# A change to a kernel

A Trainium2 kernel in raw Bass. Each change is traced through the code before it is run; then its result is given, and at the end why.

## The inputs

From the reference program:

~~~python
D_MODEL = 1024
BATCH = 1
SEQ = 256
DEPTH = 1
LRU_WIDTH = 1024
LRU_BLOCKS = 16
LRU_BLOCK_W = LRU_WIDTH // LRU_BLOCKS
CONV_WIDTH = 4
LRU_C = 8.0
HEAD_DIM = 64
N_Q_HEADS = 16
N_KV_HEADS = 4
Q_PER_KV = N_Q_HEADS // N_KV_HEADS
ATTN_WIDTH = N_Q_HEADS * HEAD_DIM
KV_WIDTH = N_KV_HEADS * HEAD_DIM
WINDOW = 128
BLOCK = 128
ROPE_THETA = 10000.0
D_FF = 2816
MACARON_SCALE = 0.5
NORM_EPS = 1e-6
MASK_VALUE = -1e30
IN_WIDTH = 2 * LRU_WIDTH + ATTN_WIDTH + 2 * KV_WIDTH + 2 * D_MODEL
IN_SPLITS = (
    LRU_WIDTH,
    2 * LRU_WIDTH,
    2 * LRU_WIDTH + ATTN_WIDTH,
    2 * LRU_WIDTH + ATTN_WIDTH + KV_WIDTH,
    2 * LRU_WIDTH + ATTN_WIDTH + 2 * KV_WIDTH,
    2 * LRU_WIDTH + ATTN_WIDTH + 2 * KV_WIDTH + D_MODEL,
)
DEPTH_2 = 2
CONV_WIDTH_2 = 512
CONV_GROUPS = 8
CONV_K = 3
MLA_HEADS = 8
MLA_Q_LORA = 256
MLA_KV_LORA = 128
MLA_NOPE = 64
MLA_ROPE = 32
MLA_V = 64
MLA_QK = MLA_NOPE + MLA_ROPE
DIL_PATTERNS = ((128, 1), (512, 4), (2048, 16))
DIL_HEADS = 8
def setup_inputs(seed=0):
    out = dict(first_inputs(seed))
    for name, value in second_inputs(seed + 1).items():
        if name != "x":
            out[name + "_2"] = value
    return out
def setup_inputs(seed=0):
    import zlib
    import numpy as np
    out = dict(_drawn_inputs(seed))
    spreads = {}
    factors = {'lru_b_a': 8.0,
     'lru_b_x': 8.0,
     'attn_sinks': 2.697,
     'ffn2_post_g': 3.133,
     'norm_g_2': 4.304,
     'b_gate_2': 4.319,
     'conv_b_2': 25.754,
     'q_a_norm_g_2': 8.0,
     'kv_a_norm_g_2': 8.0,
     'mla_q_norm_g_2': 8.0,
     'mla_k_norm_g_2': 8.0,
     'dil_q_norm_g_2': 30.447,
     'dil_k_norm_g_2': 30.14}
    for name, (base, spread) in spreads.items():
        noise = np.random.default_rng([zlib.crc32(name.encode()), seed]).standard_normal(out[name].shape)
        drawn = base * np.exp(spread * noise) if base else spread * noise
        out[name] = jnp.asarray(drawn.astype(out[name].dtype))
    for name, factor in factors.items():
        out[name] = (out[name] * factor).astype(out[name].dtype)
    return out
~~~

## The kernel

This version passes the check below. Parts that the changes do not touch are left out, as marked.

~~~python
import math
from contextlib import ExitStack
import concourse.bass as bass
import numpy as np
from concourse import mybir
F32 = mybir.dt.float32
F32R = mybir.dt.float32r
ALU = mybir.AluOpType
ACT = mybir.ActivationFunctionType
AX = mybir.AxisListType
P = 128
SEQ = 256
TOK = SEQ // P
D = 1024
KD = D // P
# ... lines 16 to 24 left out
ROW = 2048
# ... lines 26 to 30 left out
Q_HEADS = 16
# ... lines 32 to 69 left out
        at, after = layer_at(layer), layer_at(layer + 1)
# ... lines 71 to 89 left out
        before = taken.setdefault(p, [])
# ... lines 91 to 98 left out
C_GAIN = C_IDENT + P
C_MASK1 = C_GAIN + KD
# ... lines 101 to 117 left out
        self.eng, self.sem, self.n = eng, sem, 0
# ... lines 119 to 139 left out
DIL_UNITS = [(0, even_odd(list(range(h, h + 4)))) for h in range(0, DIL_HEADS, 4)] + [
# ... lines 141 to 143 left out
UNITS1 = [(qt, even_odd(heads)) for qt, heads in units_two_tiles(Q_HEADS)]
UNITS1_BY_DVE = 3
UNITS_MLA = units_two_tiles(MLA_HEADS)
UNITS_LAYER = len(UNITS_MLA) + len(DIL_UNITS)
def block_program(nc, x, x_feat, weights, consts, params1, gains, lru_w, layer_params, gate_bias, out):
    ctx = ExitStack()
    with ctx:
        def sb(name, shape, dt=F32, align=32):
            return ctx.enter_context(nc.sbuf_tensor(name, shape, dt, align_bytes=align))
        def sem(name):
            return ctx.enter_context(nc.semaphore(name))
# ... lines 155 to 157 left out
        x_hi = sb("x_hi", [P, KD, SEQ], F32R, ROW)
        x_lo = sb("x_lo", [P, KD, SEQ], F32R, ROW)
        y1_hi = sb("y1_hi", [P, KD, SEQ], F32R, ROW)
        y1_lo = sb("y1_lo", [P, KD, SEQ], F32R, ROW)
        y2_hi = sb("y2_hi", [P, KD, SEQ], F32R, ROW)
        y2_lo = sb("y2_lo", [P, KD, SEQ], F32R, ROW)
# ... lines 164 to 177 left out
        first_gain = cst[:, C_GAIN:C_GAIN + KD]
# ... lines 179 to 200 left out
        lru_blocks = view(0, 2, KD, P)
        par = view(2048, N_B1)
        half_bias = view(2152, 2 * KD)
        c4 = view(2168, KD)
        soft = view(2176, 6, KD)
        sink_exp = view(2224, TOK * Q_HEADS)
        kv_tok = view(2304, TOK, 512)
        q_t = view(3328, KD, SEQ)
        k_t = view(5376, KV_HEADS // 2, SEQ)
        gate_t = view(5888, 2, TOK, D)
        xb = view(9984, KD, XB_W)
        xc = view(12064, KD, SEQ)
        lru_a = view(14112, KD, SEQ)
        lru_i = view(16160, KD, SEQ)
        lru_e = view(18208, KD, SEQ)
        q_tok = view(14112, TOK, D)
        lru_tl = view(9984, KD, SEQ)
# ... lines 218 to 256 left out
        def first_feat(k):
            at = (k % 4) * SEQ
            return norm[:, k // 4, at:at + SEQ]
        def first_pair(q):
            at = (q % 2) * 2 * SEQ
            return norm[:, q // 2, at:at + 2 * SEQ]
        def sums_of(u):
            qt, heads = UNITS1[u]
            lo = qt * Q_HEADS + min(heads)
            return lo, lo + len(heads)
        def norm_count(n, tok, b):
            return 4 * n + 2 * tok + b + 1 if n else b + 1
        def hidden_count(f, i, toks):
            return (FF_STEPS + 1) * f + i + 1 + (toks[0] if len(toks) == 1 else 0)
        def pair(fill):
            return psum[:, 2 * (fill % 2):2 * (fill % 2) + 2, :]
        def strided(v):
            return v.rearrange("p (a r) -> p r a", r=STRIDE)
        def grouped(v):
            return v.rearrange("p (r a) -> p r a", r=STRIDE)
        def second_half(fill):
            return pair(fill).rearrange("p b n -> p (b n)")
        def wide(b, n):
            return psum[:, b:8, :].rearrange("p b n -> p (b n)")[:, 0:n]
        HEAD_BANKS = [(6, 0, 0), (7, 4, 0), (6, 0, 1), (7, 4, 1)]
        def head_bank(e):
            bank, f0, tok = HEAD_BANKS[e]
            return (psum[:, bank, :].rearrange("p (f q) -> p f q", q=P),
                    (slice(None), slice(f0, f0 + 4), slice(tok * P, (tok + 1) * P)))
        raw_loaded = [sem(f"raw_loaded{i}") for i in range(RAW + 2)]
        pre_loaded = [sem(f"pre_loaded{i}") for i in range(5)]
        gate_done = sem("gate_done")
        pre_scaled = sem("pre_scaled")
        hi_ready = sem("hi_ready")
        lo_ready = sem("lo_ready")
        weights_used = sem("weights_used")
# ... lines 293 to 298 stand in the diff
        gain_loaded = sem("gain_loaded")
        layer_loaded = sem("layer_loaded")
        bias_loaded = sem("bias_loaded")
        x_ready = sem("x_ready")
        x_stored = sem("x_stored")
        power_set = sem("power_set")
        mean_ready = sem("mean_ready")
        act_step = sem("act_step")
        dve_step = sem("dve_step")
        squares_ready = sem("squares_ready")
        rstd_ready = sem("rstd_ready")
        idle_operand = sem("idle_operand")
        first_rows_done = sem("first_rows_done")
        norm_turned = sem("norm_turned")
        norm_hi = sem("norm_hi")
        norm_lo = sem("norm_lo")
        post_squares = sem("post_squares")
        post_rstd = sem("post_rstd")
        swish_tanh = sem("swish_tanh")
        scale_ready = sem("scale_ready")
        hidden_ready = sem("hidden_ready")
        hidden_turned = sem("hidden_turned")
        hidden_hi = sem("hidden_hi")
        hidden_lo = sem("hidden_lo")
        act_freed = sem("act_freed")
        dve_freed = sem("dve_freed")
        scores_ready = sem("scores_ready")
# ... lines 326 to 379 left out
        mla_squares = sem("mla_squares")
        mla_sums = sem("mla_sums")
        mla_rstd = sem("mla_rstd")
        mla_ready = sem("mla_ready")
        mla_turned = sem("mla_turned")
        mla_copied = sem("mla_copied")
        silu_tanh = sem("silu_tanh")
        ya_ready = sem("ya_ready")
        ya_hi = sem("ya_hi")
        ya_lo = sem("ya_lo")
        FILLS1 = "AAAAA" + "AA" + "AA" + "A" + "AA" + "AAA" + "VVVV"
        (F_KV, F_Q0, F_Q1, F_XB0, F_XB1, F_GATE0, F_GATE1, F_R0, F_I0, F_GL0, F_R1, F_I1, F_GL1, F_GA0,
         F_GA1, F_PL0, F_PL1, F_PA0, F_PA1) = range(19)
        FILLS2 = "AAA" + "AA" + "AAAAAAA" + "VV" + "AVVV" + "VVVVVV" + "VVVVVV"
        FREED = {"A": act_freed, "V": dve_freed}
        def freed(fill, layer=None):
            fills = FILLS1 if layer is None else FILLS2
            who = fills[fill]
            n = fills[:fill + 1].count(who)
            if layer is None:
                return FREED[who], n
            return FREED[who], At(FILLS1.count(who) + n, layer, FILLS2.count(who))
        def fill_of(chunk):
            return chunk if chunk < 3 else chunk + 2
        def chunk_at(base, chunk):
            return base + (4 * chunk if chunk < 3 else 4 * chunk + 3)
        block = ctx.enter_context(nc.Block())
# ... lines 407 to 417 stand in the diff
            done = TOK * (2 + LAYERS)
            sp.wait_ge(x_ready, done + 1)
            sp.dma_start(out[0:P, :], res[:, 0, :]).then_inc(x_stored, 16)
            for h in range(2):
                part = slice(512 * h, 512 * (h + 1))
                sp.wait_ge(x_ready, done + 2 + h)
                sp.dma_start(out[P:2 * P, part], res[:, 1, part]).then_inc(x_stored, 16)
            sp.wait_ge(x_stored, 16 * 3)
        @block.gpsimd
        def _(pool):
            pool.memset(power[:, :], -0.5).then_inc(power_set, 1)
            pool.wait_ge(power_set, 1)
            jobs = 0
            def inverse_root(at, n, width, done, factor=1.0):
                nonlocal jobs
                jobs = jobs + 1
                pool.tensor_scalar(mean[:, 0:n], squares[:, at:at + n],
                                   1.0 / (width * factor ** 2), EPS / factor ** 2,
                                   ALU.mult, ALU.add).then_inc(mean_ready, 1)
                pool.wait_ge(mean_ready, jobs)
                pool.tensor_tensor(rstd[:, at:at + n], mean[:, 0:n], power[:, 0:n], ALU.pow).then_inc(done, 1)
            def pre_root(n, tok):
                pool.wait_ge(squares_ready, TOK * n + tok + 1)
                inverse_root(tok, 1, D, rstd_ready)
                pool.wait_ge(rstd_ready, TOK * n + tok + 1)
            def post_root(n, tok):
                pool.wait_ge(post_squares, TOK * n + tok + 1)
# ... lines 445 to 472 left out
        def _(act):
# ... lines 474 to 501 left out
            def x_copy(n, tok):
                for b in range(2):
                    act.wait_ge(norm_turned, 4 * (n - 1) + 2 * tok + b + 1)
                    act.activation(x_hi[:, 4 * b:4 * b + 4, tok * P:(tok + 1) * P],
                                   psum[:, 4 + 2 * tok + b, :].rearrange("p (k s) -> p k s", s=P), ACT.Copy
                                   ).then_inc(norm_hi, 1)
            def first_copy(q):
                act.wait_ge(feat_loaded[q], 16)
                for k in (2 * q, 2 * q + 1):
                    ins = act.activation(x_hi[:, k, :], first_feat(k), ACT.Copy, scale=first_gain[:, k:k + 1])
                ins.then_inc(norm_hi, 1)
# ... lines 513 to 540 left out
            def block1_scales():
                act.wait_ge(params_loaded, 16)
                act.wait_ge(small_loaded, 16)
                step.link(act.activation(soft[:, 0, :], par[:, B_LAM:B_LAM + KD], ACT.Abs))
# ... lines 545 to 614 left out
                swish(f, i, 1, base)
                refill(g + 3, 1)
                x_copy(2 * f + 1, 0)
                hidden_copy(f, i, (1,))
                for _ in range(5):
                    refill(g + 6, 1)
                post_square(2 * f, 1, base + FFN_TILES)
                refill(g + 8, 1)
                pre_square(2 * f + 1, 1)
                refill(g + 8, 1)
                refill(g + 8, 1)
            def exps(u, rows):
                act.wait_ge(max_ready, u)
                for n, (lo, hi, col) in enumerate(rows):
                    ins = act.activation(probs[:, lo:hi], probs[:, lo:hi], ACT.Exp,
                                         bias=scores_max[:, n:n + 1], accum_out=scores_sum[:, col:col + 1])
                ins.then_inc(exp_done, 1)
            def probs_copy(u):
                if u == 4:
                    return
                act.wait_ge(probs_turned, u)
                act.activation(probs_t[:, 0:512], psum[:, 4, :], ACT.Copy).then_inc(probs_act, 1)
            def chunk_done(at):
                act.wait_ge(weights_used, at)
            act.dma_start(cst[:, C_GAIN:C_MASK1], consts[:, C_GAIN:C_MASK1]).then_inc(first_gain_loaded, 16)
            act.dma_start(cst[:, C_IDENT:C_GAIN], consts[:, C_IDENT:C_GAIN]).then_inc(ident_loaded, 16)
            act.wait_ge(power_set, 1)
# ... lines 642 to 649 stand in the diff
            x_copy(1, 1)
            act.dma_start(lru_blocks.rearrange("p a f d -> p (a f d)"), lru_w).then_inc(lru_loaded, 16)
            for q in range(1, 4):
                refill(MIX_AT + q)
            chunk_done(MIX_AT + 4)
            act.activation(kv_tok, pair(F_KV), ACT.Copy).then_inc(act_freed, 1)
            for q in range(4, 8):
                refill(MIX_AT + q)
            rows1 = [[(j * P * (qt + 1), (j + 1) * P * (qt + 1), qt * Q_HEADS + min(heads) + j)
                      for j in range(len(heads))] for qt, heads in UNITS1]
            def scale_probs(u):
                act.wait_ge(sums_inverted, u - UNITS1_BY_DVE + 1)
                for lo, hi, col in rows1[u]:
                    ins = act.activation(probs[:, lo:hi], probs[:, lo:hi], ACT.Copy, scale=sum_recip[:, col:col + 1])
                ins.then_inc(probs_scaled, 1)
            def heads_copy(e):
                v, part = head_bank(e)
                act.wait_ge(values_ready, (1, 2, 4, 6)[e])
                act.activation(y2_hi[part], v, ACT.Copy).then_inc(heads_hi, 1)
            def sink_part(u):
                qt, heads = UNITS1[u]
                cols = slice(qt * Q_HEADS + min(heads), qt * Q_HEADS + min(heads) + len(heads))
                act.activation(sink_exp[:, cols], sum_recip[:, cols], ACT.Exp).then_inc(sink_done, 1)
            act.wait_ge(fold_ready, 2)
            def tanh_part(half, which):
                act.wait_ge(ri_ready, 2 * half + which + 1)
                fill = (F_R0, F_I0, F_R1, F_I1)[2 * half + which]
                dst = lru_i if which else lru_a
                for j in range(4):
                    f = 4 * half + j
                    ins = act.activation(dst[:, f, :], pair(fill)[:, j // 2, (j % 2) * SEQ:(j % 2 + 1) * SEQ],
                                         ACT.Tanh, scale=0.5, bias=half_bias[:, which * KD + f:which * KD + f + 1])
# ... lines 682 to 693 left out
            for c in range(2, MIX_CHUNKS - 2):
# ... lines 695 to 700 left out
                if 0 <= u - 1 < len(UNITS1):
# ... lines 702 to 755 left out
                if c == 14:
                    act.wait_ge(merged_turned, 1)
                    bank_copies(x_hi, 0, wide(4, 1024), 0.5, merged_hi)
                if 0 <= u < len(UNITS1):
# ... lines 760 to 764 left out
                if UNITS1_BY_DVE <= u < len(UNITS1):
# ... lines 766 to 782 left out
            bank_copies(x_hi, 4, second_half(F_PA0), 0.5, merged_hi)
# ... lines 784 to 800 left out
            for l in range(LAYERS):
# ... lines 802 to 813 left out
                UB = len(UNITS1)
# ... lines 815 to 841 left out
                for c in range(1, LAYER_CHUNKS + 2):
                    t = chunk_at(base, c)
                    u = c - 9
                    if 1 <= u <= UNITS_LAYER:
                        probs_copy(At(UB + u, l, UNITS_LAYER))
# ... lines 847 to 860 left out
                    if c == 1:
# ... lines 862 to 869 left out
                        act.sem_inc(lora_squares, 1)
# ... lines 871 to 888 left out
                    if c == 13:
                        act.wait_ge(values_ready, At(UB + 3, l, UNITS_LAYER))
# ... lines 891 to 914 left out
                    if 0 <= u < UNITS_LAYER:
                        exps(At(UB + u + 1, l, UNITS_LAYER), rows2[u])
# ... lines 917 to 961 left out
                bank_copies(x_hi, 0, wide(4, 1024), 0.5, merged_hi)
# ... lines 963 to 965 left out
                bank_copies(x_hi, 4, second_half(fill_of(LAYER_CHUNKS) + 4), 0.5, merged_hi)
# ... lines 967 to 979 left out
        def _(dve):
# ... lines 981 to 995 left out
                for b in range(2):
                    fs = slice(f0 + 2 * b, f0 + 2 * b + 2)
                    dve.wait_ge(copied, (n + (b + 1)))
                    rest(lo[:, fs, :].rearrange("p f s -> p (f s)"), src[:, 512 * b:512 * (b + 1)], scale,
                         hi[:, fs, :].rearrange("p f s -> p (f s)")).then_inc(done, 1)
            def post_scale(n, tok):
                dve.wait_ge(gain_loaded, 16 * (n + 1))
                dve.wait_ge(post_squares, TOK * n + tok + 1)
                step.link(dve.tensor_tensor(norm[:, tok, :], wide(4 + 2 * tok, D), gain_row, ALU.mult))
            def post_add(n, tok):
                dve.wait_ge(post_rstd, TOK * n + tok + 1)
                dve.scalar_tensor_tensor(res[:, tok, :], norm[:, tok, :], rstd[:, 2 + tok:3 + tok],
                                         res[:, tok, :], ALU.mult, ALU.add).then_inc(x_ready, 1)
            def pre_scale(n, tok):
                dve.wait_ge(pre_loaded[n], 16)
                if n == 2:
                    dve.wait_ge(x_ready, TOK * (n - 1) + tok + 1)
                    dve.tensor_tensor(norm[:, tok, :], res[:, tok, :], pre_rows[n], ALU.mult).then_inc(pre_scaled, 1)
                    return
                dve.wait_ge(rstd_ready, TOK * n + tok + 1)
                dve.scalar_tensor_tensor(norm[:, tok, :], res[:, tok, :], rstd[:, tok:tok + 1], pre_rows[n],
                                         ALU.mult, ALU.mult).then_inc(pre_scaled, 1)
            def x_rest(n, tok):
                for b in range(2):
                    part = (slice(None), slice(4 * b, 4 * b + 4), slice(tok * P, (tok + 1) * P))
                    dve.wait_ge(norm_hi, norm_count(n, tok, b))
# ... lines 1022 to 1028 stand in the diff
            def swish_scales(f, tok):
                dve.wait_ge(rstd_ready, 2 * TOK * f + tok + 1)
                root = rstd[:, tok:tok + 1]
                dve.tensor_scalar(ff_scale[:, tok:tok + 1], root, 0.5, None, ALU.mult).then_inc(scale_ready, 1)
                dve.scalar_tensor_tensor(ff_scale[:, TOK + tok:TOK + tok + 1], root, 0.5, root, ALU.mult, ALU.mult
                                         ).then_inc(scale_ready, 1)
            def swiglu(f, i, toks):
                ff = (ff_a, ff_b)[i % 2]
                n = TOK * (FF_STEPS * f + i)
                for tok in toks:
                    dve.wait_ge(swish_tanh, n + tok + 1)
                    dve.scalar_tensor_tensor(ff[:, tok, :], ff_t[:, tok, :], 1.0, psum[:, gate_bank(i, tok), 0:FF_STEP],
                                             ALU.add, ALU.mult).then_inc(half_swish, 1)
                for tok in toks:
                    dve.wait_ge(half_swish, n + tok + 1)
                    if i == 0:
                        dve.wait_ge(scale_ready, 2 * (TOK * f + tok) + 2)
                    dve.scalar_tensor_tensor(ff[:, tok, :], ff[:, tok, :], ff_scale[:, TOK + tok:TOK + tok + 1],
                                             psum[:, gate_bank(i, tok), FF_STEP:2 * FF_STEP], ALU.mult, ALU.mult
                                             ).then_inc(hidden_ready, 1)
            def hidden_rest(f, i, toks):
                dve.wait_ge(hidden_hi, hidden_count(f, i, toks))
                cols = slice(toks[0] * P, (toks[-1] + 1) * P)
                h = 2 * (i % 2)
                dve.tensor_tensor(y1_lo[:, h:h + 2, cols],
                                  psum[:, 2, :].rearrange("p (a s) -> p a s", s=SEQ)[:, :, cols],
                                  y1_hi[:, h:h + 2, cols].bitcast(F32), ALU.subtract).then_inc(hidden_lo, 1)
# ... lines 1056 to 1146 left out
                tmp = [t_.rearrange("p (a b) -> p a b", b=shape[-1]) if len(shape) == 3 else
                       t_.rearrange("p (a b c) -> p a b c", a=shape[1], b=shape[2]) for t_ in temps]
                for dst, a, b in ((0, first, cos), (1, second, sin), (2, second, cos), (3, first, sin)):
                    step.mark(dve.tensor_tensor(tmp[dst], a, b, ALU.mult))
                step.sync()
                step.mark(dve.tensor_tensor(first, tmp[0], tmp[1], ALU.subtract))
                step.mark(dve.tensor_tensor(second, tmp[2], tmp[3], ALU.add))
                step.sync()
            e, two_e, t_, t2, poly = (soft[:, j, :] for j in range(1, 6))
            def block1_constants(part):
                if part == 0:
                    dve.wait_ge(params_loaded, 16)
                    dve.tensor_scalar(half_bias, par[:, B_BA:B_BA + 2 * KD], 0.5, None, ALU.mult
                                      ).then_inc(fold_ready, 1)
                    dve.wait_ge(abs_exp, 1)
                    step.link(dve.tensor_scalar(two_e, e, 2.0, None, ALU.add))
                    step.link(dve.reciprocal(two_e, two_e))
                    step.link(dve.tensor_tensor(t_, e, two_e, ALU.mult))
                    step.link(dve.tensor_tensor(t2, t_, t_, ALU.mult))
                    step.link(dve.tensor_scalar(poly, t2, 1.0 / 17.0, 1.0 / 15.0, ALU.mult, ALU.add))
                for odd in (13, 11, 9, 7) if part == 0 else (5, 3, 1):
                    step.link(dve.tensor_tensor(poly, poly, t2, ALU.mult))
                    step.link(dve.tensor_scalar(poly, poly, 1.0 / odd, None, ALU.add))
                if part == 1:
                    step.link(dve.tensor_tensor(poly, poly, t_, ALU.mult))
                    step.link(dve.tensor_scalar(t_, par[:, B_LAM:B_LAM + KD], -1.0, 0.0, ALU.mult, ALU.max))
                    step.link(dve.scalar_tensor_tensor(t_, poly, 2.0, t_, ALU.mult, ALU.add))
# ... lines 1174 to 1179 stand in the diff
            for tok in range(TOK):
                swish_scales(0, tok)
            ffn(0, FFN1_AT)
            dve.wait_ge(small_loaded, 16)
            x_rest(1, 1)
            for q in range(1, 4):
                refill(MIX_AT + q)
            temps = [probs[:, 0:512], probs[:, 512:], probs_t[:, 0:512], probs_t[:, 512:]]
            def rotate_q(tok):
                q = q_tok[:, tok, :].rearrange("p (h n) -> p h n", h=Q_HEADS)
                c_, s_ = (rope1[:, j, tok, :].unsqueeze(1).broadcast_to([P, Q_HEADS, HALF]) for j in range(2))
                rotate(q[:, :, 0:HALF], q[:, :, HALF:], c_, s_, temps)
            def conv1(half, taps):
                dve.wait_ge(conv_begun, half + 1)
                dve.wait_ge(edge_cleared, 1)
                fs = range(4 * half, 4 * half + 4)
                w = par[:, B_CONVW:B_CONVW + CONV1 * KD]
                for tap in taps:
                    if tap > 1:
                        step.sync()
                    for f in fs:
                        ins = dve.scalar_tensor_tensor(xc[:, f, :], xb[:, f, tap:tap + SEQ],
                                                       w[:, tap * KD + f:tap * KD + f + 1], xc[:, f, :],
                                                       ALU.mult, ALU.add)
                        if tap < CONV1 - 1:
                            step.mark(ins)
                if tap == CONV1 - 1:
# ... lines 1207 to 1283 left out
            for c in range(2, MIX_CHUNKS - 2):
                t = At(MIX_AT + 4 * c)
                u = c - 6
                if 0 <= u - 1 < len(UNITS1) and c not in (11, 12):
# ... lines 1288 to 1304 left out
                if 0 <= u < len(UNITS1):
                    qt, heads = UNITS1[u]
# ... lines 1307 to 1327 left out
                if c == 14:
                    bank_rests(x_lo, x_hi, 0, wide(4, 1024), 0.5, merged_hi, 0, merged_lo)
                if c == 4:
                    rotate_q(1)
                    dve.sem_inc(rope_ready, 1)
# ... lines 1333 to 1362 left out
            bank_rests(x_lo, x_hi, 4, second_half(F_PA0), 0.5, merged_hi, 2, merged_lo)
# ... lines 1364 to 1381 left out
            for l in range(LAYERS):
# ... lines 1383 to 1419 left out
                def gate_heads(u, qt, gate, residues=1):
                    dve.wait_ge(values_ready, At(UB + u, l, UNITS_LAYER))
# ... lines 1422 to 1427 left out
                def normalise(u):
# ... lines 1429 to 1431 left out
                    dve.wait_ge(exp_done, At(UB + u + 1, l, UNITS_LAYER))
# ... lines 1433 to 1451 left out
                UB = len(UNITS1)
                for c in range(1, LAYER_CHUNKS + 2):
                    t = chunk_at(base, c)
                    u = c - 9
                    if 1 <= u <= UNITS_LAYER:
                        probs_copy(At(UB + u, l, UNITS_LAYER), 8)
# ... lines 1458 to 1462 left out
                    if c == 14:
# ... lines 1464 to 1468 left out
                        dve.sem_inc(dve_freed, 1)
                    if c == 15:
# ... lines 1471 to 1475 left out
                        dve.sem_inc(dve_freed, 1)
                    if c == 16:
# ... lines 1478 to 1481 left out
                        dve.sem_inc(dve_freed, 1)
                        dve.tensor_tensor(a_z, a_z, a_y, ALU.mult).then_inc(ya_ready, 1)
                    if 17 <= c <= 22:
# ... lines 1485 to 1492 left out
                        dve.sem_inc(dve_freed, 1)
# ... lines 1494 to 1498 left out
                    if 0 <= u < UNITS_LAYER:
                        un = At(UB + u + 1, l, UNITS_LAYER)
# ... lines 1501 to 1516 left out
                    if 0 <= u < UNITS_LAYER:
                        normalise(u)
                    if c == 1:
# ... lines 1520 to 1529 left out
                        dve.sem_inc(lora_ready, 1)
# ... lines 1531 to 1545 left out
                    if c == 9 + UNITS_LAYER:
                        gate_heads(UNITS_LAYER, 1, gate_of(1), STRIDE).then_inc(values_read, 1)
# ... lines 1548 to 1576 left out
                    if c == 7:
# ... lines 1578 to 1583 left out
                        dve.sem_inc(mla_ready, 1)
# ... lines 1585 to 1602 left out
                bank_rests(x_lo, x_hi, 0, wide(4, 1024), 0.5, merged_hi, At(4, l, 4), merged_lo)
# ... lines 1604 to 1608 left out
                bank_rests(x_lo, x_hi, 4, second_half(fill_of(LAYER_CHUNKS) + 4), 0.5, merged_hi, At(6, l, 4),
# ... lines 1610 to 1633 left out
        def _(pe):
# ... lines 1635 to 1669 left out
            def dense_features(t, q, out_):
                parts = [(f, j) for f in range(4) for j in range(2)]
                pe.wait_ge(hi_ready, t + 1)
                for f, j in parts:
                    lh = [w[:, j * 512 + f * P:j * 512 + (f + 1) * P] for w in slot(t)]
                    rh = [v[:, 2 * q + j, :] for v in (x_hi, x_lo)]
# ... lines 1676 to 1678 left out
                for f, j in parts:
                    ins = pe.matmul(out_[:, f // 2, (f % 2) * SEQ:(f % 2 + 1) * SEQ],
                                    slot(t)[1][:, j * 512 + f * P:j * 512 + (f + 1) * P], x_hi[:, 2 * q + j, :],
                                    start=False, stop=2 * q + j == KD - 1, skip_group_check=True)
                ins.then_inc(weights_used, 1)
            def dense_strided(t, q, out_):
                pe.wait_ge(hi_ready, t + 1)
                for tok in range(TOK):
                    ins = rows_product(t, tok, (x_hi, x_lo), (2 * q, 2 * q + 1), 512,
# ... lines 1688 to 1692 left out
            def turn_norm(n, tok):
                pe.wait_ge(pre_scaled, TOK * (n - 1) + tok + 1)
                for k in range(KD):
# ... lines 1696 to 1699 left out
            def norm_product(n, t, tok, q, out_, width=512):
                pe.wait_ge(norm_lo, norm_count(n, tok, q // 2 if n else q))
                return one_half(t, tok, (x_hi, x_lo), (2 * q, 2 * q + 1), width, lambda tok_, n0, n1: out_[:, n0:n1],
# ... lines 1703 to 1791 left out
                first_piece()
                for j in range(2):
                    down(f, i, 1, j)
            def first_chunks(n, base, widths, begun=0):
                for tok in range(TOK):
                    for c in range(2):
                        for q in range(4):
                            if tok == 0 and c == 1 and q == 3:
                                turn_norm(n, 1)
                            if tok or 4 * c + q >= begun:
                                norm_product(n, base + 4 * c + q, tok, q, pair(c)[:, tok, :], widths[c])
            def fill_ready(fill, l=None):
                if fill >= 2:
                    pe.wait_ge(*freed(fill - 2, l))
            def scores(u, items):
                for out_, q_, k_ in items:
                    ins = pe.matmul(out_, q_, k_, start=True, stop=True)
                ins.then_inc(scores_ready, 1)
            def probs_read(u):
                pe.wait_ge(probs_act, u)
                pe.wait_ge(probs_dve, u)
            def turn_probs(ready, u, places):
                pe.wait_ge(ready, u)
                for b, at in enumerate(places):
                    ins = turn(wide(4, 1024)[:, at * P:(at + 1) * P], probs[:, b * P:(b + 1) * P])
                ins.then_inc(probs_turned, 1)
            def warm(n):
# ... lines 1819 to 1825 stand in the diff
            def k_rows(h, width):
                return k_t[HEAD * (h % 2):HEAD * (h % 2 + 1), h // 8, 0:width]
            def v_cols(h, s):
                kv = 2 * (h // 8) + h % 2
                return kv_tok[:, s, (KV_HEADS + kv) * HEAD:(KV_HEADS + kv + 1) * HEAD]
            def places1(qt):
                if qt == 0:
                    return range(8)
                return [4 * i + 2 * s + j for i in range(2) for j in range(2) for s in range(TOK)]
            def values1(u):
                qt, heads = UNITS1[u]
                probs_read(At(u + 1))
                if u in (2, 4):
                    pe.wait_ge(heads_lo, u // 2)
                n = len(heads) // 2 * P
                bank, at = ((6, 0), (7, 0), (6, 0), (6, n), (7, 0), (7, n))[u]
                for s in range(qt + 1):
                    for i in range(2):
                        first = (i * (qt + 1) + s) * n
                        ins = pe.matmul(psum[i * HEAD:(i + 1) * HEAD, bank, at:at + n], v_cols(min(heads) + i, s),
                                        probs_t[:, first:first + n], start=s == 0, stop=s == qt)
                ins.then_inc(values_ready, 1)
            def out_products(t, turn_second, n, following):
                def out_of(h):
                    return lambda tok, n0, n1: psum[:, 4 + 2 * tok + h, :]
                def piece(j, tok):
# ... lines 1852 to 1854 left out
                    return one_half(t + j, tok, (x_hi, x_lo), (2 * k, 2 * k + 1), 512, out_of(h), k == 0, k == 3)
# ... lines 1856 to 1890 left out
            for c in range(2, MIX_CHUNKS - 1):
# ... lines 1892 to 1895 left out
                def unit_scores():
                    qt, heads = UNITS1[u]
                    width = P * (qt + 1)
                    if u:
                        probs_read(At(u))
                    else:
                        pe.wait_ge(q_copied, 1)
                        pe.wait_ge(q_copied_b, 1)
                        pe.wait_ge(k_copied, 1)
                    half = len(heads) // 2
                    order = [n + half * b for n in range(half) for b in range(2)]
                    scores(u, [(wide(4, 1024)[:, n * width:(n + 1) * width], q_rows(heads[n], qt),
                                k_rows(heads[n], width)) for n in order])
                for q in range(4):
# ... lines 1910 to 1912 left out
                        fill_ready(F_PL1)
                    if c in (11, 12):
                        h, k = PAIRED[4 * (c - 11) + q]
                        pe.wait_ge(lru_lo, k // 2 + 1)
                        dense(t + q, (y1_hi, y1_lo), (2 * k, 2 * k + 1), 512,
                              lambda tok, n0, n1: pair(F_PL0 + h)[:, tok, :], k == 0, k == 3)
                    elif 3 <= c <= 6:
                        dense_features(t + q, q, pair(chunk_fill[c]))
                    elif c < 15:
                        xs = (x_hi, x_lo) if c < 11 else (y2_hi, y2_lo)
                        dense(t + q, xs, (2 * q, 2 * q + 1), 512,
                              lambda tok, n0, n1: pair(chunk_fill[c])[:, tok, :], q == 0, q == 3)
                    elif c == 15 and q == 0:
                        out_products(t, lambda: turn_merged1(1), 0, 2)
                    if c == 14 and q == 1:
                        turn_merged1(0)
                    if c == 4 and q == 3:
                        pe.wait_ge(rope_ready, 1)
                        for pr in range(KD):
                            for tok in range(TOK):
                                ins = turn(wide(4, 2048)[:, pr * SEQ + tok * P:pr * SEQ + (tok + 1) * P],
                                           q_tok[:, tok, pr * P:(pr + 1) * P])
                        ins.then_inc(qk_turned, 1)
                    if c == 5 and q == 1:
                        pe.wait_ge(q_copied, 1)
                        for j in range(2):
                            for tok in range(TOK):
# ... lines 1940 to 1949 stand in the diff
                               places1(UNITS1[u][0]))
                if c == 6:
                    gates_ri(0)
                if c == 7:
                    gates_ri(1)
            ffn(1, lambda: norm_product(3, LAYER_AT, 0, 0, pair(0)[:, 0, :], 416))
            for l in range(LAYERS):
                base = At(LAYER_AT, l, LAYER_TILES)
                UB = len(UNITS1)
                def unit_items(u):
                    if u < len(UNITS_MLA):
                        qt, heads = UNITS_MLA[u]
                        width = P * (qt + 1)
                        return [(wide(4, 1024)[:, n * width:(n + 1) * width], mla_t[0:QK, h, qt * P:(qt + 1) * P],
                                 mla_t[0:QK, MLA_HEADS + h, 0:width]) for n, h in enumerate(heads)]
                    qt, heads = DIL_UNITS[u - len(UNITS_MLA)]
                    return [item for group in range(DIL_GROUPS) for item in dil_items(qt, heads, group)]
                def dil_items(qt, heads, g):
                    width = SEQ * (qt + 1)
                    half = len(heads) // 2
                    items = []
                    for res in range(STRIDE if g else 1):
                        for n in [m + half * b for m in range(half) for b in range(2)]:
                            h = heads[n]
                            r = slice(HEAD * (h % 2), HEAD * (h % 2 + 1))
                            rows = wide(4, 1024)[:, n * width:(n + 1) * width]
                            q_, k_ = dil_q[r, 4 * g + h // 2, qt * P:(qt + 1) * P], dil_k[r, 4 * g + h // 2, :]
# ... lines 1977 to 1989 left out
                def unit_values(u):
                    probs_read(At(UB + u + 1, l, UNITS_LAYER))
                    if u == 3:
                        pe.wait_ge(values_read, At(1, l, 4))
                    if u == 5:
                        pe.wait_ge(values_read, At(2, l, 4))
                    if u < len(UNITS_MLA):
                        qt, heads = UNITS_MLA[u]
                        for n in range(0, len(heads), 2):
                            ins = head_pair(heads[n], qt, [(s_, mla_v[:, s_, :]) for s_ in range(qt + 1)],
                                            (n * (qt + 1), (n + 1) * (qt + 1)))
                    else:
                        qt, heads = DIL_UNITS[u - len(UNITS_MLA)]
                        for n in range(0, len(heads) // 2):
                            ins = dil_pair(min(heads) + 2 * n, qt, (n, n + len(heads) // 2))
                    ins.then_inc(values_ready, 1)
# ... lines 2006 to 2051 left out
                for c in range(2, LAYER_CHUNKS):
                    t = chunk_at(base, c)
                    u = c - 9
                    fill = fill_of(c)
                    fill_ready(fill, l)
                    for q in range(4):
                        if 10 <= c <= 15:
                            dense_features(t + q, q, pair(fill))
                        elif 8 <= c <= 9:
                            dense_strided(t + q, q, pair(fill))
                        else:
                            dense(t + q, (x_hi, x_lo), (2 * q, 2 * q + 1), 512,
                                  lambda tok, n0, n1: pair(fill)[:, tok, :], q == 0, q == 3)
                        if c == 2 and q == 1:
                            pe.wait_ge(lora_ready, At(1, l, 1))
                            z = norm[:, 0, :].rearrange("p (t n) -> p t n", t=TOK)
                            for f in range(3):
                                for tok in range(TOK):
                                    ins = turn(wide(4, 1024)[:, f * SEQ + tok * P:f * SEQ + (tok + 1) * P],
                                               z[:, tok, f * P:(f + 1) * P])
                            ins.then_inc(lora_turned, 1)
                        if 5 <= c <= 7 and q == 1 or c == 8 and q == 0:
                            turn_dil(c - 3)
                        if c == 8 and q == 1:
                            pe.wait_ge(mla_ready, At(1, l, 1))
                            turn_mla(0)
                            pe.wait_ge(dil_copied, At(6, l, 6))
                            turn_mla(1)
# ... lines 2080 to 2093 stand in the diff
                        turn_dil(c - 2)
                    if c == 2:
                        pe.wait_ge(*freed(1, l))
                        for tok in range(TOK):
                            if tok:
                                pe.wait_ge(*freed(2, l))
                            for k in range(2):
                                if tok == 0:
                                    pe.wait_ge(hi_ready, t + 5 + k)
                                ins = rows_product(t + (4 + k), tok, (y2_hi[:, 4:, :], y2_lo[:, 4:, :]), (k,),
                                                   MLA_HEADS * QK,
                                                   lambda tok_, n0, n1: wide(2 * ((3 + tok_) % 2), 1024)[:, n0:n1],
                                                   k == 0, k == 1)
                                if tok:
                                    ins.then_inc(weights_used, 1)
                        pe.wait_ge(dil_copied, At(1, l, 6))
                        dense(t + 6, (y2_hi[:, 6:, :], y2_lo[:, 6:, :]), (0,), 1024,
                              lambda tok, n0, n1: wide(4 + 2 * tok, 1024)[:, n0:n1], True, True)
                def turn_merged(half):
                    out_ = second_half(fill_of(LAYER_CHUNKS) + 4) if half else wide(4, 1024)
                    for f in range(4):
                        if f % 2 == 0:
                            pe.wait_ge(merged_ready, At(3 + 2 * half + f // 2, l, 4))
                        for tok in range(TOK):
                            ins = turn(out_[:, f * SEQ + tok * P:f * SEQ + (tok + 1) * P],
                                       merged2[:, tok, (4 * half + f) * P:(4 * half + f + 1) * P])
                    ins.then_inc(merged_turned, 1)
# ... lines 2121 to 2201 left out
def constants(first_gain):
    c = np.zeros((P, N_CONST), np.float32)
    c[:, C_GAIN:C_GAIN + KD] = columns(first_gain)
# ... lines 2205 to 2230 left out
def kernel(**inputs):
# ... lines 2232 to 2241 left out
    lru_w = np.zeros((P, 2, KD, P), np.float32)
    for a, name in enumerate(("lru_w_a", "lru_w_x")):
        w = named[name][0]
        for f in range(KD):
# ... lines 2246 to 2260 left out
    arrays = {
        "x": named["x"].reshape(SEQ, D),
        "x_feat": named["x"].reshape(SEQ, KD // 2, 2, P).transpose(1, 3, 2, 0).reshape(KD // 2, P, 2 * SEQ), "weights": weight_tiles(named), "consts": constants(named["ffn1_pre_g"][0]),
# ... lines 2264 to 2273 left out
~~~

## The check

Each version is built for the chip and then run in the instruction-level simulator with its race detector on. The run must end, and the outputs must be finite and agree with the reference within bounds. A version can fail by a data race, a semaphore race, a deadlock, NaN or inf, wrong values, a read of memory that it has not written, or a refusal by the build. The simulator fills memory that was never written with NaN and refuses most reads of bytes that still belong to an earlier tile.

## Change 1, to the kernel above

~~~diff
--- before.py
+++ after.py
@@ -293,6 +293,7 @@
         x_loaded = [sem(f"x_loaded{i}") for i in range(TOK)]
         feat_loaded = [sem(f"feat_loaded{i}") for i in range(KD // 2)]
         first_gain_loaded = sem("first_gain_loaded")
+        first_high = sem("first_high")
         ident_loaded = sem("ident_loaded")
         params_loaded = sem("params_loaded")
         small_loaded = sem("small_loaded")
@@ -407,11 +408,13 @@
         @block.sync
         def _(sp):
             for t in range(ALL_TILES):
-                if t < KD // 2:
+                if 0 < t < KD // 2:
                     sp.dma_start(first_pair(t), x_feat[t, :, :]).then_inc(feat_loaded[t], 16)
                 if PLACE_LAST[t] is not None:
                     sp.wait_ge(lo_ready, PLACE_LAST[t] + 1)
                 sp.dma_start(raw_place(t), weights[t, :, :]).then_inc(raw_loaded[PLACE[t]], 16)
+                if t == 0:
+                    sp.dma_start(first_pair(0), x_feat[0, :, :]).then_inc(feat_loaded[0], 16)
                 if t == 3:
                     for tok in range(TOK):
                         sp.dma_start(res[:, tok, :], x[tok * P:(tok + 1) * P, :]).then_inc(x_loaded[tok], 16)
@@ -642,8 +645,12 @@
             act.activation(scores_max[:, 0:1], power[:, 0:1], ACT.Tanh)
             act.wait_ge(first_gain_loaded, 16)
             for q in range(4):
-                first_copy(q)
+                if q:
+                    first_copy(q)
                 refill(0, 1)
+                if q == 0:
+                    act.wait_ge(first_high, 1)
+                    act.sem_inc(norm_hi, 1)
             pre_square(0, 0)
             pre_square(0, 1)
             ffn(0, FFN1_AT)
@@ -1022,7 +1029,10 @@
                     dve.tensor_tensor(x_lo[part], psum[:, 4 + 2 * tok + b, :].rearrange("p (k s) -> p k s", s=P),
                                       x_hi[part].bitcast(F32), ALU.subtract).then_inc(norm_lo, 1)
             def first_rest(q):
-                dve.wait_ge(norm_hi, norm_count(0, 0, q))
+                if q:
+                    dve.wait_ge(norm_hi, norm_count(0, 0, q))
+                else:
+                    dve.wait_ge(first_high, 1)
                 for k in (2 * q, 2 * q + 1):
                     ins = rest(x_lo[:, k, :], first_feat(k), first_gain[:, k:k + 1], x_hi[:, k, :])
                 ins.then_inc(norm_lo, 1)
@@ -1174,6 +1184,10 @@
                     dve.tensor_scalar(c4, t_, -0.5 * LRU_C, None, ALU.mult).then_inc(fold_ready, 1)
             dve.memset(gate_t[:, 0, 0, 0:512], 0.0).then_inc(idle_operand, 1)
             dve.wait_ge(first_gain_loaded, 16)
+            dve.wait_ge(feat_loaded[0], 16)
+            for k in range(2):
+                ins = dve.tensor_scalar(x_hi[:, k, :], first_feat(k), first_gain[:, k:k + 1], None, ALU.mult)
+            ins.then_inc(first_high, 1)
             for q in range(4):
                 first_rest(q)
                 refill(0, 1)
@@ -1819,7 +1833,7 @@
                 for _ in range(n):
                     pe.matmul(psum[:, 0, 0:SEQ], gate_t[:, 0, 0, 0:P], gate_t[:, 0, 0, 0:SEQ], start=True, stop=True)
             pe.wait_ge(idle_operand, 1)
-            warm(6)
+            warm(5)
             ffn(0, lambda: norm_product(1, MIX_AT, 0, 0, pair(0)[:, 0, :], 512))
             def q_rows(h, qt):
                 return q_t[HEAD * (h % 2):HEAD * (h % 2 + 1), h // 2, qt * P:(qt + 1) * P]
@@ -1940,10 +1954,10 @@
                                 ins = turn(psum[:, 4, j * SEQ + tok * P:j * SEQ + (tok + 1) * P],
                                            kv_tok[:, tok, j * P:(j + 1) * P])
                         ins.then_inc(qk_turned, 1)
+                    if q == 0 and 0 <= u < len(UNITS1):
+                        unit_scores()
                     if q == 0 and 1 <= u <= len(UNITS1):
                         values1(u - 1)
-                    if q == 0 and 0 <= u < len(UNITS1):
-                        unit_scores()
                 if 0 <= u < len(UNITS1):
                     by_dve = u < UNITS1_BY_DVE
                     turn_probs(probs_normed if by_dve else probs_scaled, u + 1 if by_dve else u - UNITS1_BY_DVE + 1,
@@ -2080,14 +2094,14 @@
                         if c == 8 and q == 2:
                             turn_mla(2)
                             turn_mla(3)
-                        if q == 0 and 1 <= u <= UNITS_LAYER:
-                            unit_values(u - 1)
                         if q == 0 and 0 <= u < UNITS_LAYER:
                             if u:
                                 probs_read(At(UB + u, l, UNITS_LAYER))
                             else:
                                 pe.wait_ge(mla_copied, At(4, l, 4))
                             scores(u, unit_items(u))
+                        if q == 0 and 1 <= u <= UNITS_LAYER:
+                            unit_values(u - 1)
                     if 0 <= u < UNITS_LAYER:
                         turn_probs(probs_normed, At(UNITS1_BY_DVE + u + 1, l, UNITS_LAYER), range(8))
                     if c in (2, 3):
~~~

### Trace

1. The hunks in order.
- New semaphore `first_high`.
- SP queue: `x_feat[0]` is issued after weight tile 0.
- ACT start: `first_copy(0)` is dropped. After the q=0 refill come a wait on `first_high` and `sem_inc(norm_hi, 1)`.
- `first_rest(0)` waits on `first_high`, not `norm_hi`.
- DVE start: a wait on `feat_loaded[0]` and two `tensor_scalar` writes to `x_hi[:, 0:2, :]`.
- PE: `warm(6)` becomes `warm(5)` on bank 0.
- Block 1: `unit_scores()` (banks 4 and 5) moves ahead of `values1(u - 1)` (banks 6 and 7).
- Layers: the same swap with `unit_values(u - 1)`.

2. SP loop. At t=0, `0 < t` is false. Weight tile 0 goes out, then `if t == 0` sends `x_feat[0]` into `first_pair(0)`, which is `norm[:, 0, 0:512]`. At t=1, 2 and 3 the feature DMA precedes the weights as before. Each `feat_loaded[t]` still gets exactly 16 from one DMA. `PLACE_LAST[0]` is set in unprinted lines. Were it a number, `lo_ready` would be awaited before the first tile existed, and the passing code already runs that line in the same position relative to tile 0. The only new dependency would be features behind that wait, and tile 0 has no earlier tile to wait for. No cycle appears here.

3. New DVE writes. Is everything read there in place? `first_feat(0)` is `norm[:, 0, 0:256]` and `first_feat(1)` is `norm[:, 0, 256:512]`, both covered by `dve.wait_ge(feat_loaded[0], 16)`. `first_gain` is `cst[:, C_GAIN:C_GAIN+KD]`, covered by `dve.wait_ge(first_gain_loaded, 16)`. The operands are SBUF float32 with a [P,1] pointer scalar at its own dtype, and the output is `x_hi`, F32R. DVE already writes F32R tiles (`x_lo` in `x_rest`), so the output form has a printed counterpart. The value is feature times gain, what ACT's Copy with `scale` gave. Even if the two engines rounded differently, `first_rest` computes the remainder from the `x_hi` actually stored, so hi + lo stays the product.

4. Same-engine read after write. The Trainium skill's VectorE page warns that the next DVE op can read stale bytes without a semaphore. `first_rest(0)` reads `x_hi[:, 0, :]` and `x_hi[:, 1, :]` just written. Here `ins.then_inc(first_high, 1)` sits on the k=1 instruction, and `dve.wait_ge(first_high, 1)` stands before the reads. The k=0 write is earlier on the same queue, which the PSUM page calls strict FIFO for VectorE. The two instructions write different columns. The wait closes both.

5. `norm_hi` counting. `norm_count(0, 0, q)` is q+1.
- ACT adds 1 by `sem_inc` after q=0, then one each from `first_copy(1)`, `(2)` and `(3)`: total 4.
- `first_rest(1)` waits for 2, `first_rest(3)` for 4.
- Later `norm_count(1, 0, 0)` is 5, and the first `x_copy` supplies the fifth.

A `sem_inc` is not a completion signal for an earlier ACT instruction, per the skill's PSUM page. Does anything take it for one? It stands for the DVE write, and `act.wait_ge(first_high, 1)` precedes it in the sequencer. The next increment rides on `first_copy(1)`, issued after it, so value 2 cannot come from later work alone. All increments still belong to ACT. `first_high` itself has one increment and two waits for 1, with no ambiguity.

6. Start-up cycle? ACT at q=0 runs `refill(0, 1)` and only then waits for `first_high`. DVE reaches `first_high` after the memset, the gain and the features; none needs ACT compute (the gain DMA was queued by ACT before its waits). DVE's refill after `first_rest(0)` may need ACT's hi half, which comes before ACT's wait. At q=1, ACT does `first_copy(1)`, then a refill; DVE's `first_rest(1)` needs `norm_hi` 2. The chain moves forward. The body of `refill` is left out, but its calls keep order and count on both engines.

7. Readers and later writers of `x_hi[:, 0:2, :]`. PE reads after `pe.wait_ge(norm_lo, norm_count(...))`, where `norm_lo` 1 follows `first_rest(0)`, itself after `first_high`. ACT's later `x_copy` overwrites these columns; ACT waited on `first_high`, so write against write is ordered. `norm` slot 0 is now read only by DVE for q=0, and DVE is the printed engine that rewrites it later. That leaves one reader fewer to order.

8. `warm(5)`. Each matmul has `start=True, stop=True` on bank 0, from memset `gate_t` zeros behind `idle_operand`. No counter is attached, and the following group on bank 0 comes in PE program order. One fewer changes only time.

9. Block 1 swap, by hand.
- c=6, u=0: only `unit_scores()`, with the q/k waits.
- c=7, u=1: `probs_read(At(1))`, scores of unit 1 to banks 4 and 5, then `values1(0)`, whose `probs_read(At(1))` is already met.
- c=9, u=3: scores of unit 3, then `values1(2)` waits `heads_lo` 1 and writes bank 6.
- c=11, u=5: `values1(4)` waits `heads_lo` 2, bank 7.
- c=12, u=6: values only.

Scores overwrite banks 4 and 5, where the turned probabilities were. `probs_read` waits `probs_act` and `probs_dve`, so both copies out are complete.

10. Can the swap deadlock? Scores need only the wait that values also took first. Values formerly delayed scores by `heads_lo`; that delay is gone, so PE publishes `scores_ready` earlier. Values themselves now follow only a matmul batch whose waits they share. No new edge blocks.

11. Was `scores_ready` a stand-in for values being finished? The risk is a writer of `probs_t` or of banks 6 and 7 released too early. `probs_t` is rewritten by `probs_copy(u)` after `probs_turned`; `turn_probs` still comes after `values1` in PE order, and matmuls complete in program order. DVE scratch uses `probs_t` in `rotate_q(1)` at c=4, before u=0. Banks 6 and 7 are read by `heads_copy` behind explicit `values_ready`, and rewritten behind `heads_lo`. `exps` writes only `probs`, `scores_max` is read there, and `probs` is not read by values. Those paths close.

12. Layer swap. c=9: u=0 waits `mla_copied` At(4), scores only. c=10: `probs_read`, scores of unit 1, then `unit_values(0)`. At u−1=3 the wait is `values_read` At(1), now after the scores. Width: `dil_items` uses `SEQ*(qt+1)` per head in `wide(4, 1024)`, so banks 4 and 5. `head_pair` and `dil_pair` are left out; in the old order the scores came right after the values, without a wait for anyone to read them, so values cannot lie in banks 4 and 5. Printed readers wait `values_ready` (`gate_heads`). Whether some hidden DVE write to a value operand leaned on `scores_ready` cannot be seen.

13. Weighing. No printed line yields a fault. The riskiest new access is `first_rest(0)` reading `x_hi` just after DVE wrote it, closed by `dve.wait_ge(first_high, 1)`. The next is the early score write to banks 4 and 5, closed by `probs_read`. The remaining doubt is a hidden line that used `scores_ready` for values, which would be a data race. The forecast is a pass.

Verdict before the run: it passes the check (chance of passing: 87 in 100).

### Result

The version passed the check. It also gave the right result on a Trainium2 chip.

## Why change 1 passed

A near version failed with a semaphore race:

~~~text
SemaphoreRace: Activation (I-1098) increments semaphore 140:norm_hi from 1 to 2 and is not ordered after DVE (I-3176)'s wait for it >= 1, which can be met by DVE (I-3174) (incremented it to 1) and also by this update: on hardware the wait may pass after either.
~~~

From that version to this one:

~~~diff
--- before.py
+++ after.py
@@ -294,4 +294,5 @@
         feat_loaded = [sem(f"feat_loaded{i}") for i in range(KD // 2)]
         first_gain_loaded = sem("first_gain_loaded")
+        first_high = sem("first_high")
         ident_loaded = sem("ident_loaded")
         params_loaded = sem("params_loaded")
@@ -648,4 +649,7 @@
                     first_copy(q)
                 refill(0, 1)
+                if q == 0:
+                    act.wait_ge(first_high, 1)
+                    act.sem_inc(norm_hi, 1)
             pre_square(0, 0)
             pre_square(0, 1)
@@ -1026,5 +1030,8 @@
                                       x_hi[part].bitcast(F32), ALU.subtract).then_inc(norm_lo, 1)
             def first_rest(q):
-                dve.wait_ge(norm_hi, norm_count(0, 0, q))
+                if q:
+                    dve.wait_ge(norm_hi, norm_count(0, 0, q))
+                else:
+                    dve.wait_ge(first_high, 1)
                 for k in (2 * q, 2 * q + 1):
                     ins = rest(x_lo[:, k, :], first_feat(k), first_gain[:, k:k + 1], x_hi[:, k, :])
@@ -1181,5 +1188,5 @@
             for k in range(2):
                 ins = dve.tensor_scalar(x_hi[:, k, :], first_feat(k), first_gain[:, k:k + 1], None, ALU.mult)
-            ins.then_inc(norm_hi, 1)
+            ins.then_inc(first_high, 1)
             for q in range(4):
                 first_rest(q)
@@ -1827,5 +1834,5 @@
                     pe.matmul(psum[:, 0, 0:SEQ], gate_t[:, 0, 0, 0:P], gate_t[:, 0, 0, 0:SEQ], start=True, stop=True)
             pe.wait_ge(idle_operand, 1)
-            warm(6)
+            warm(5)
             ffn(0, lambda: norm_product(1, MIX_AT, 0, 0, pair(0)[:, 0, :], 512))
             def q_rows(h, qt):
~~~

The delicate place is the first increment of `norm_hi`. `x_hi[:, 0:2, :]`, the part for q=0, is now written by DVE, while the later increments of `norm_hi` come from ACT's `first_copy` calls.

In the near version the DVE `tensor_scalar` pair itself carried `ins.then_inc(norm_hi, 1)`, and `first_rest(0)` waited for `norm_hi` >= 1. No printed line ordered ACT after that wait or after DVE's increment, so `first_copy(1)` could raise the same semaphore before either. The message says so: Activation's increment from 1 to 2 is not ordered after DVE's wait for >= 1, which either update can meet. Had ACT's come first, DVE could read `x_hi` before its own write was complete.

In the passing version DVE signals `first_high`, which has one increment only, and `first_rest(0)` waits on it. ACT runs `act.wait_ge(first_high, 1)` before `act.sem_inc(norm_hi, 1)`, so every printed start-up increment of `norm_hi` comes from ACT, and DVE's first wait on it is for 2. With ACT alone counting, 2 cannot be reached without `first_copy(1)`.

The deciding rule, that a wait must not be satisfiable by an unordered different increment, comes from the message. That the DVE read needs a semaphore at all comes from the Trainium skill's VectorE page, which measured stale same-engine reads.

The trace in hindsight. The forecast was right. Steps 4 and 5 decided it: the `first_high` wait before the read, and the count of 1 by `sem_inc` plus three from `first_copy`, total 4, with `norm_count(1, 0, 0)` equal to 5. Both recount correctly. Step 5 also names the hazard that the near version met, that a later increment might supply an earlier value, and closes it.

Step 11 is wrong where it says that `exps` writes only `probs`, but its `accum_out=scores_sum[:, col:col + 1]` writes `scores_sum` as well. The printed `values1` does not read `scores_sum`, so the step's conclusion stands. Steps 2 and 6 leaned on left-out lines (`PLACE_LAST[0]`, the body of `refill`), and step 12 inferred the banks of `head_pair` and `dil_pair` from the old order. The clean run settles the doubt about a hidden user of `scores_ready` for this check.

To carry over. When one step of a semaphore's sequence moves to another engine, check that each wait's value can be reached only through the increment it stands for; a separate one-shot semaphore, with the original engine still doing the counting, achieves that here.
